# A change to a kernel

A Trainium2 kernel in raw Bass. Each change is traced through the code before it is run; then its result is given, and at the end why.

## The inputs

From the reference program:

~~~python
D_MODEL = 1024
BATCH = 1
SEQ = 2048
DEPTH = 2
DEC_BATCH = 8
DEC_SEQ = 4
PAST_LEN = 2048
PAGE_SIZE = 128
FOX_HEAD_DIM = 128
FOX_HEADS = D_MODEL // FOX_HEAD_DIM
FOX_WIDTH = FOX_HEADS * FOX_HEAD_DIM
Q_BLOCK = 128
N_MEM = 256
X_HEADS = 4
X_HEAD_DIM = 128
X_WIDTH = X_HEADS * X_HEAD_DIM
POOL_WINDOWS = (2, 4, 8, 16)
POOL_GROUPS = len(POOL_WINDOWS)
POOL_WIDTH = D_MODEL
POOL_GC = POOL_WIDTH // POOL_GROUPS
POOL_HIST = max(POOL_WINDOWS) - 1
BRANCH_WIDTH = FOX_WIDTH + X_WIDTH
FOX_IN = 3 * FOX_WIDTH + FOX_HEADS + X_WIDTH + BRANCH_WIDTH
POOL_IN = POOL_WIDTH + X_WIDTH + BRANCH_WIDTH
EPS = 1e-6
kernel_name = 'hybrid_fox_pool_memxattn_step'
_drawn_inputs = setup_inputs
def setup_inputs(seed: int = 0) -> dict:
    key = jax.random.key(seed)
    ks = jax.random.split(key, 20)
    f32 = jnp.float32
    n_pages = PAST_LEN // PAGE_SIZE
    n_used = DEC_BATCH * n_pages
    n_pool = n_used + (n_used + 3) // 4
    def nrm(k, shape, s=1.0):
        return s * jax.random.normal(k, shape, f32)
    page_table = jax.random.permutation(ks[9], n_pool)[:n_used].reshape(DEC_BATCH, n_pages).astype(jnp.int32)
    return {
        'x_prompt': nrm(ks[0], (BATCH, SEQ, D_MODEL)),
        'x_sample': nrm(ks[1], (DEC_BATCH, DEC_SEQ, D_MODEL)),
        'mem_prompt': nrm(ks[2], (BATCH, N_MEM, D_MODEL)),
        'cache_fox_k': nrm(ks[3], (n_pool, PAGE_SIZE, FOX_HEADS, FOX_HEAD_DIM)),
        'cache_fox_v': nrm(ks[4], (n_pool, PAGE_SIZE, FOX_HEADS, FOX_HEAD_DIM)),
        'cache_fox_logf': jax.nn.log_sigmoid(nrm(ks[5], (n_pool, PAGE_SIZE, FOX_HEADS)) + 4.0),
        'cache_mem_k': nrm(ks[6], (DEPTH, DEC_BATCH, N_MEM, X_HEADS, X_HEAD_DIM)),
        'cache_mem_v': nrm(ks[7], (DEPTH, DEC_BATCH, N_MEM, X_HEADS, X_HEAD_DIM)),
        'state_pool': nrm(ks[8], (DEC_BATCH, POOL_HIST, POOL_WIDTH)),
        'page_table': page_table,
        'norm_pre': 1.0 + nrm(ks[10], (DEPTH, D_MODEL), 0.1),
        'norm_post': 1.0 + nrm(ks[11], (DEPTH, D_MODEL), 0.1),
        'mem_norm': 1.0 + nrm(ks[12], (DEPTH, D_MODEL), 0.1),
        'w_mem_kv': nrm(ks[13], (DEPTH, D_MODEL, 2 * X_WIDTH), D_MODEL ** -0.5),
        'fox_w_in': nrm(ks[14], (D_MODEL, FOX_IN), D_MODEL ** -0.5),
        'fox_b_f': nrm(ks[15], (FOX_HEADS,), 0.01),
        'pool_w_in': nrm(ks[16], (D_MODEL, POOL_IN), D_MODEL ** -0.5),
        'pool_w_group': nrm(ks[17], (POOL_GROUPS, POOL_GC, POOL_GC), POOL_GC ** -0.5),
        'pool_scale': 1.0 + nrm(ks[18], (POOL_WIDTH,), 0.1),
        'w_out': nrm(ks[19], (DEPTH, BRANCH_WIDTH, D_MODEL), BRANCH_WIDTH ** -0.5),
    }
def setup_inputs(seed=0):
    import zlib
    import numpy as np
    out = dict(_drawn_inputs(seed))
    spreads = {}
    factors = {'fox_b_f': 21.467}
    for name, (base, spread) in spreads.items():
        noise = np.random.default_rng([zlib.crc32(name.encode()), seed]).standard_normal(out[name].shape)
        drawn = base * np.exp(spread * noise) if base else spread * noise
        out[name] = jnp.asarray(drawn.astype(out[name].dtype))
    for name, factor in factors.items():
        out[name] = (out[name] * factor).astype(out[name].dtype)
    return out
~~~

## The kernel

This version passes the check below. Parts that the changes do not touch are left out, as marked.

~~~python
from contextlib import ExitStack
import concourse.bass as bass
from concourse import mybir
from concourse.alu_op_type import AluOpType as ALU
F32 = mybir.dt.float32
F32R = mybir.dt.float32r
BF16 = mybir.dt.bfloat16
I32 = mybir.dt.int32
ACT = mybir.ActivationFunctionType
AX = mybir.AxisListType
ds = bass.ds
P = 128
# ... lines 13 to 15 left out
NQ = SEQ // P
DB, TN = 8, 4
NS = DB * TN
# ... lines 19 to 21 left out
FH, XH, HD = 8, 4, 128
XW = XH * HD
BW = D + XW
# ... lines 25 to 46 left out
def make_constants(nc, stack):
# ... lines 48 to 70 left out
    return dict(ident=ident, ones=ones, ones_r=ones_r, ident_b=ident_b, mask_b=mask_b), Work(1, [(0, 1)], dict(pool=pool, pe=pe))
class Work:
    def __init__(self, steps, plan, programs):
        self.steps, self.plan, self.programs = steps, plan, programs
    def due(self, at):
        for (a0, n0), (a1, n1) in zip(self.plan, self.plan[1:]):
            if at < a1:
                return n0 + max(0, int((n1 - n0) * (at - a0) / (a1 - a0)))
        return self.plan[-1][1]
# ... lines 80 to 101 left out
class Half:
    def __init__(self, states, chunks, stores, ready, token_outs=None):
        self.states, self.chunks, self.stores, self.ready, self.token_outs = states, chunks, stores, ready, token_outs
def project_pass(nc, tag, const, banks, w, halves, columns, zT, bufs, rows, works, past_gates=None):
# ... lines 106 to 122 left out
    with ExitStack() as s:
# ... lines 124 to 238 left out
        def _(dve):
            beside = Beside(works, "dve", dve)
            def split(t):
# ... lines 242 to 250 left out
            split(0)
            beside.advance(0)
            for t in range(1, FIRST):
                split(t)
            for n, t, ch, part, q, at in slots():
                if part is not None:
                    continue
                if opens(n, q) is not None:
                    split(opens(n, q))
# ... lines 260 to 262 left out
        def _(pe):
            beside = Beside(works, "pe", pe)
            beside.advance(0)
            for n, t, ch, part, q, at in slots():
# ... lines 267 to 281 left out
                if q == 0 and t % N0 == 0:
                    half(t).ready(pe, ch)
# ... lines 284 to 319 left out
def prompt_gates(nc, stack, room, const, bank, zT, f_row, bias_f, lf_prompt, cT, plan, ready, freed=()):
# ... lines 321 to 334 left out
    def sp(sp):
        for i in range(STEPS):
            if i == 0:
                for sem, v in freed:
                    sp.wait_ge(sem, v)
                ready(sp)
# ... lines 341 to 378 left out
        for i in range(STEPS):
            if i == 2:
                dve.wait_ge(f_in, 32)
                dve.wait_ge(abs_d, 1)
                nc.vector.tensor_scalar(fT[:, :], fT[:, :], b_col[:, :], 0.0, ALU.add, ALU.min).then_inc(low_d, 1)
            if i == 5:
                dve.wait_ge(low_d, 1)
                dve.wait_ge(log_d, 1)
                nc.vector.tensor_sub(fT[:, :], fT[:, :], mag[:, :]).then_inc(sub_d, 1)
            if i == 6:
                dve.wait_ge(tr_d, 1)
                nc.vector.tensor_copy(lf[:, :, :], bank[:, 0:NQ * FH].rearrange("p (n h) -> p n h", h=FH)).then_inc(lf_d, 1)
                dve.wait_ge(lf_d, 1)
                dve.wait_ge(zer, 2)
                nc.vector.tensor_copy(pad[0][:, Z:, :], lf[:, :, :]).then_inc(scan_d, 1)
            if i == 7:
                for n, step in enumerate((1, 2, 4, 8)):
                    dve.wait_ge(scan_d, n + 1)
                    nc.vector.tensor_add(pad[(n + 1) % 2][:, Z:, :], pad[n % 2][:, Z:, :],
                                         pad[n % 2][:, Z - step:Z - step + NQ, :]).then_inc(scan_d, 1)
            yield
    def pe(pe):
        for i in range(STEPS):
            if i == 6:
                pe.wait_ge(sub_d, 1)
                for n in range(NQ):
                    last = nc.tensor.transpose(bank[:, n * FH:(n + 1) * FH], fT[:, n * P:(n + 1) * P], ident[0:FH, 0:FH])
                last.then_inc(tr_d, 1)
            if ROUND0 <= i < ROUND0 + ROUNDS:
                r = i - ROUND0
                if r == 0:
                    pe.wait_ge(scan_d, 5)
                    pe.wait_ge(tri, 2)
                else:
                    pe.wait_ge(row_d, r)
                for m in range(4):
                    n = 4 * r + m
                    out = bank[0:FH, m * P:(m + 1) * P]
                    nc.tensor.matmul(out, lf[:, n, :], upto[:, :], start=True, stop=False)
                    last = nc.tensor.matmul(out, pad[0][:, Z - 1 + n, :], ones[:, :], start=False, stop=True)
                last.then_inc(ct_d, 1)
            yield
    return Work(STEPS, plan, dict(sp=sp, pool=pool, pe=pe, act=act, dve=dve))
def fox_attention(nc, const, banks, zT, cT, bT, v_out, staging, output):
    ident, ones_r, ident_b, mask_b = (const[n] for n in ("ident", "ones_r", "ident_b", "mask_b"))
    QB, NB, LAG, CK = 2, 3, 2, 4
    QW, CC = QB * P, 512
    NCH = NQ // QB
    NS_, NJ = FH * NQ, FH * NCH
    pieces = [(q + 4) // 4 for q in range(NQ)] * FH
    first = [sum(pieces[:n]) for n in range(NS_ + 1)]
    S_BANKS, T_BANKS = banks[0:4], banks[4:6]
    OUT = [(banks[6 + n][:, 0:QW], banks[6 + n][:, QW:2 * QW]) for n in range(2)]
    with ExitStack() as s:
        c = Core(nc, s, "fa")
        raws = [staging[:, n, :].rearrange("p (u c) -> p u c", u=2) for n in range(2)]
        q_hi, q_lo = (c.sb(n, [P, SEQ], F32R) for n in ("q_hi", "q_lo"))
        k_hi, k_lo = (c.sb(n, [P, 2, SEQ], F32R) for n in ("k_hi", "k_lo"))
        v = c.sb("v", [P, 2, SEQ])
        c_bc, decay = c.sb("c_bc", [P, SEQ]), c.sb("decay", [P, SEQ])
        sc = c.sb("sc", [P, NB, SEQ])
        pT = c.sb("pT", [P, 2, NQ, QW])
        gate, mix = c.sb("gate", [P, 2, QW]), c.sb("mix", [P, 2, QW])
        mx, nm = c.sb("mx", [P, NB, 4]), c.sb("nm", [P, NB])
        rs, rr = c.sb("rs", [P, 2, QB]), c.sb("rr", [P, 2, QB])
        dg = c.sb("dg", [P, QB, P])
        dg_hi, dg_lo = (c.sb(n, [P, QB, P], F32R) for n in ("dg_hi", "dg_lo"))
        raw_in = [[c.sem(f"{n}_loaded{u}") for u in range(2)] for n in "qk"]
        v_in = [[c.sem(f"v{u}_loaded{ch}") for ch in range(CK)] for u in range(2)]
        hi_d, lo_d = [c.sem(f"{n}_hi_done") for n in "qk"], [c.sem(f"{n}_lo_done") for n in "qk"]
        c_in, dec_d = c.sem("c_loaded"), c.sem("decay_ready")
        g_in, mix_out = ([c.sem(f"{n}{u}") for u in range(2)] for n in ("gate_loaded", "mix_stored"))
        last_head = NCH * (FH - 1)
        def output_ready(sp):
            sp.wait_ge(mix_out[last_head % 2], 16 * (last_head // 2 + 1))
            for n in range(2):
                sp.wait_ge(lo_d[n], CK * FH)
        s_done, s_used, nm_d, p_done = (c.sem(n) for n in ("scores_done", "scores_used", "maxima_ready", "exp_done"))
        t_done, tc_d, rr_d = (c.sem(n) for n in ("p_transposed", "pT_copied", "row_inverse_ready"))
        dg_d, dgl_d, r_done, o_done = (c.sem(n) for n in ("diagonals_made", "diagonals_split", "inverse_spread", "pv_done"))
# ... lines 459 to 465 stand in the diff
                yield (x, x if x < NS_ else None, x - LAG if LAG <= x < NS_ + LAG else None,
                       divmod(x - LAG - QB, QB) if LAG + QB <= x < NS_ + LAG + QB else None,
                       pair(LAG), pair(LAG + 2 * QB))
        def splits(x):
            if x < 0:
                return [(n, 0, ch) for ch in range(CK) for n in range(2)] if x == -1 else []
            out = []
            for n in range(2):
                h, rest = divmod(x - 4 - n, NQ)
                if rest % 4 == 0 and 1 <= h + 1 < FH:
                    out.append((n, h + 1, rest // 4))
            return out
        def part(n, h, ch):
            cols = slice(CC * ch, CC * (ch + 1))
            return (slice(None), cols) if n == 0 else (slice(None), h % 2, cols)
        def parts(qs, qt):
            return max(pieces[qs] if qs is not None else 0, pieces[qt] if qt is not None else 0)
        @block.sync
        def _(sp):
            def load(n, h, ch):
                i = CK * h + ch
                if i >= 2:
                    sp.wait_ge(lo_d[n], i - 1)
                src = zT[n * D + h * P:n * D + (h + 1) * P, CC * ch:CC * (ch + 1)]
                sp.dma_start(raws[n][:, i % 2, :], src).then_inc(raw_in[n][i % 2], 16)
            def load_v(h, ch):
                if h >= 2:
                    sp.wait_ge(o_done, NCH * (h - 1))
                to = v[:, h % 2, CC * ch:CC * (ch + 1)].rearrange("p (n d) -> p n d", d=P)
                src = v_out[4 * ch:4 * ch + 4, :, h:h + 1, :].rearrange("n p o d -> p n (o d)")
                sp.dma_start(to, src).then_inc(v_in[h % 2][ch], 16)
            def decays(h):
                if h:
                    sp.wait_ge(dec_d, CK * h)
                sp.dma_start(c_bc[:, :], cT[h, :].partition_broadcast(P)).then_inc(c_in, 16)
            def gates(J):
                h, j = divmod(J, NCH)
                if J >= 2:
                    sp.wait_ge(mix_d, J - 1)
                sp.dma_start(gate[:, J % 2, :], zT[3 * D + XW + h * P:3 * D + XW + (h + 1) * P, QW * j:QW * (j + 1)]).then_inc(g_in[J % 2], 16)
            def store(J):
                h, j = divmod(J, NCH)
                sp.wait_ge(mix_d, J + 1)
                sp.dma_start(bT[h * P:(h + 1) * P, QW * j:QW * (j + 1)], mix[:, J % 2, :]).then_inc(mix_out[J % 2], 16)
            for n in range(2):
                load(n, 0, 0)
            decays(0)
            load_v(0, 0)
            for ch in range(1, CK):
                for n in range(2):
                    load(n, 0, ch)
                load_v(0, ch)
            for ch in range(2):
                for n in range(2):
                    load(n, 1, ch)
            for ch in range(CK):
                load_v(1, ch)
            for J in range(2):
                gates(J)
            beside = Beside(ahead, "sp", sp)
            for x, qs, qt, product, jr, jm in steps():
                for n, h, ch in splits(x - 1) if x else []:
                    i = CK * h + ch + 2
                    if i < CK * FH:
                        load(n, i // CK, i % CK)
                if qs is not None and qs % NQ == NQ - 2 and qs // NQ + 1 < FH:
                    decays(qs // NQ + 1)
                h, ch = divmod(x - LAG - 2 * QB - 1, NQ)
                if 1 <= h < FH - 1 and ch % 2 == 0 and ch // 2 < CK:
                    load_v(h + 1, ch // 2)
                if jm is not None:
                    store(jm)
                    if jm + 2 < NJ:
                        gates(jm + 2)
                beside.advance(x)
            beside.rest()
            for u in range(2):
                sp.wait_ge(mix_out[u], 16 * NJ // 2)
        @block.gpsimd
        def _(pool):
            def split(n, h, ch):
# ... lines 547 to 550 left out
            for n, h, ch in splits(-1):
                if n:
                    split(n, h, ch)
            for x, qs, qt, _, J, jm in steps():
                if J is not None:
                    pool.wait_ge(rr_d, J + 1)
                    nc.gpsimd.tensor_tensor(dg[:, :, :], ident[:, :].unsqueeze(1).broadcast_to([P, QB, P]),
                                            rr[:, J % 2, :].unsqueeze(2).broadcast_to([P, QB, P]), ALU.mult).then_inc(dg_d, 1)
# ... lines 559 to 565 left out
                for n, h, ch in splits(x):
                    if n:
                        split(n, h, ch)
        @block.tensor
        def _(pe):
            for x, qs, qt, product, _, _ in steps():
                n_parts = max(1, parts(qs, qt))
                for p in range(n_parts):
# ... lines 574 to 591 left out
                    if product is not None:
                        J, half = product
                        h, j = divmod(J, NCH)
                        n_keys = QB * (j + 1) // 2
# ... lines 596 to 598 left out
                        for n in (n_keys * half + y for y in shared):
                            if n == 0:
                                if J >= 2:
                                    pe.wait_ge(mix_d, J - 1)
                                pe.wait_ge(tc_d, first[QB * (J + 1)])
                            if n % 4 == 0:
                                pe.wait_ge(v_in[h % 2][n // 4], 16 * (h // 2 + 1))
                            c0 = max(0, n - QB * j) * P
                            last = nc.tensor.matmul(OUT[J % 2][0][:, c0:QW], v[:, h % 2, n * P:(n + 1) * P], pT[:, J % 2, n, c0:QW],
                                                    start=(n == 0), stop=(n == QB * (j + 1) - 1))
                            if n == QB * (j + 1) - 1:
# ... lines 610 to 625 left out
        def _(act):
            def split(n, h, ch):
# ... lines 628 to 634 left out
            for n, h, ch in splits(-1):
                split(n, h, ch)
            beside = Beside(ahead, "act", act)
            for x, qs, qt, _, _, _ in steps():
                if qt is not None:
                    q, J = qt % NQ, qt // QB
                    for p in range(pieces[qt]):
                        g, a = first[qt] + p, qt % QB
# ... lines 643 to 648 left out
                if qs is not None:
                    J, w = qs // QB, (qs % NQ + 1) * P
# ... lines 651 to 653 left out
                    nc.scalar.activation(sc[:, qs % NB, 0:w], sc[:, qs % NB, 0:w], ACT.Exp, bias=nm[:, qs % NB:qs % NB + 1],
                                         accum_out=rs[:, J % 2, qs % QB:qs % QB + 1]).then_inc(p_done, 1)
                for n, h, ch in splits(x):
                    split(n, h, ch)
# ... lines 658 to 660 left out
        def _(dve):
            def split(n, h, ch):
# ... lines 663 to 667 left out
            for n, h, ch in splits(-1):
                if n == 0:
                    split(n, h, ch)
            n_dec = 0
            beside = Beside(ahead, "dve", dve)
            for x, qs, qt, _, jr, jm in steps():
# ... lines 674 to 703 left out
                if jr is not None:
                    dve.wait_ge(p_done, QB * (jr + 1))
# ... lines 706 to 708 left out
                for n, h, ch in splits(x):
                    if n == 0:
                        split(n, h, ch)
                beside.advance(x)
            beside.rest()
def memory_rows(nc, stack, room, tag, const, banks, mem, layers, plan):
# ... lines 715 to 729 left out
    wh_d, wl_d, k_d, ev = (c.sem(n) for n in ("w_hi_done", "w_lo_done", "k_done", "copied"))
# ... lines 731 to 838 left out
    return Work(len(steps), plan, dict(sp=sp, pe=pe, act=act, dve=dve)), [(out, 16 * NT * len(layers)) for out in out_d]
def norm_rows(nc, stack, room, tag, const, banks, tiles, hold, gain, plan):
# ... lines 841 to 930 left out
    return Work(STEPS, plan, dict(sp=sp, pe=pe, act=act, dve=dve)), lambda pe, n: pe.wait_ge(lo_d, 2 * n)
def memory_attention(nc, stack, room, tag, const, banks, zT, xq_row, gate_row, bT, k_mem, v_mem, plan, ready, freed=()):
    ident = const["ident"]
    NT = NM // P
    NCH, NU, NPAIR = NQ // 4, XH * NQ // 4, XH * NQ // 2
# ... lines 936 to 965 left out
    def sp(sp):
        for i, pair, tr, u_q, u_g, u_o, u_m, u_s in steps():
# ... lines 968 to 972 left out
            for U in ([0, 1] if i == 0 else [u_q] if u_q is not None and u_q >= 2 else []):
                h, cols = at(U)
                if U == NU // 2:
                    ready(sp)
# ... lines 977 to 1122 left out
    return Work(STEPS, plan, dict(sp=sp, pool=pool, pe=pe, act=act, dve=dve)), [(m, 16 * NU // 2) for m in mix_out]
def memory_sample(nc, stack, room, tag, const, banks, zT, q_row, gate_row, bT, k_mem, v_mem, plan, ready, freed=()):
# ... lines 1125 to 1146 left out
    def sp(sp):
        row = lambda r0: zT[r0:r0 + XW, cols].rearrange("(h p) n -> p h n", p=P)
        for i in range(STEPS):
            if i == 0:
                for sem, v in freed:
                    sp.wait_ge(sem, v)
                ready(sp)
# ... lines 1154 to 1174 left out
    def pe(pe):
        for i in range(STEPS):
# ... lines 1177 to 1191 left out
            if b is not None:
                pe.wait_ge(k_in[b % 2], 16 * (b // 2 + 1))
                for t, copied in enumerate((ka_d, kv_d)):
                    if b:
                        pe.wait_ge(copied, b)
# ... lines 1197 to 1272 left out
                dve.wait_ge(s_done, b + 1)
                nc.vector.tensor_reduce(nm[:, b:b + 1], S_BANK[b % 2], axis=AX.X, op=ALU.max, negate=True).then_inc(nm_d, 1)
            b = batch(i, 2)
            if b is not None:
                dve.wait_ge(p_d, b + 1)
                nc.vector.reciprocal(rr[:, b:b + 1], rs[:, b:b + 1]).then_inc(rr_d, 1)
            yield
    return Work(STEPS, plan, dict(sp=sp, pool=pool, pe=pe, act=act, dve=dve)), [(out_d, 16)]
class Output:
    NK, T, WR, BR = BW // P, NQ + 1, 3, 3
    def __init__(self, nc, stack, tag, bT, w, gain, x_prompt, x_sample, y_prompt, y_sample, kept):
        self.nc, self.stack, self.bT, self.w, self.gain, self.kept = nc, stack, bT, w, gain, kept
        self.tiles = [(t * P, P, x_prompt[t * P:(t + 1) * P, :], y_prompt[t * P:(t + 1) * P, :]) for t in range(NQ)]
        self.tiles.append((SEQ, NS, x_sample, y_sample))
        c = self.c = Core(nc, stack, tag)
        self.w_in = [c.sem(f"w_loaded{u}") for u in range(self.WR)]
        self.b_in, self.x_in, self.y_out = ([c.sem(f"{n}{u}") for u in range(2)] for n in ("b_loaded", "x_loaded", "y_stored"))
        self.g_in, self.whi_d, self.wlo_d, self.bhi_d, self.blo_d = (c.sem(n) for n in (
            "gain_loaded", "w_hi_done", "w_lo_done", "b_hi_done", "b_lo_done"))
        self.mm, self.sq_d, self.ms_d, self.rt_d, self.ri_d = (c.sem(n) for n in (
            "multiplied", "sumsq_done", "meansq_done", "root_done", "rinv_done"))
        self.yn_d, self.yx_d = c.sem("y_normed"), c.sem("y_ready")
        self.order = [("b", 0), ("w", 0), ("b", 1)] + [("w", k) for k in range(1, self.NK)] + [("b", 2)]
        self.early = self.order[:2 + kept] if kept else []
        self.ahead_loads = self.order[:2 + kept + self.WR] if kept else []
        self.w_raw = c.sb("w_raw", [P, self.WR, D])
        self.b_raw = [c.sb("b_raw0", [P, self.NK, P])]
        self.w_parts, self.b_parts = [], []
        if kept:
            self.w_parts.append([c.sb(f"{n}_kept", [P, kept, D], F32R) for n in ("w_hi", "w_lo")])
            self.b_parts += [[c.sb(f"{n}{u}", [P, self.NK, P], F32R) for n in ("b_hi", "b_lo")] for u in range(2)]
    def allocate(self):
        c = self.c
        self.w_parts.append([c.sb(n, [P, self.NK - self.kept, D], F32R) for n in ("w_hi", "w_lo")])
        self.b_parts += [[c.sb(f"{n}{u}", [P, self.NK, P], F32R) for n in ("b_hi", "b_lo")] for u in range(len(self.b_parts), self.BR)]
        self.b_raw.append(c.sb("b_raw1", [P, self.NK, P]))
        self.x, self.y = c.sb("x", [P, 2, D]), c.sb("y", [P, 2, D])
        self.g_bc = c.sb("g_bc", [P, D])
        self.ss, self.st = c.sb("ss", [P, 2, 2]), c.sb("st", [P, 2, 4])
    def weights(self, k):
        if k < self.kept:
            return [t[:, k, :] for t in self.w_parts[0]]
        return [t[:, k - self.kept, :] for t in self.w_parts[-1]]
    def slot(self, t):
        return 0 if self.kept and t == 1 else t % 2
    def loads(self, t):
        return sum(1 for n in range(t + 1) if self.slot(n) == self.slot(t))
    def load(self, sp, kind, n):
        if kind == "b":
            col, rows = self.tiles[n][0:2]
            same = [t for t in range(n) if self.slot(t) == self.slot(n)]
            if same:
                sp.wait_ge(self.blo_d, same[-1] + 1)
            sp.dma_start(self.b_raw[self.slot(n)][:, :, 0:rows],
                         self.bT.rearrange("(k p) n -> p k n", p=P)[:, :, col:col + rows]).then_inc(self.b_in[self.slot(n)], 16)
        else:
            if n >= self.WR:
                sp.wait_ge(self.wlo_d, n - self.WR + 1)
            sp.dma_start(self.w_raw[:, n % self.WR, :], self.w[n * P:(n + 1) * P, :]).then_inc(self.w_in[n % self.WR], 16)
    def high(self, act, kind, n):
        nc = self.nc
        if kind == "b":
            rows = self.tiles[n][1]
            act.wait_ge(self.b_in[self.slot(n)], 16 * self.loads(n))
            if n >= self.BR:
                act.wait_ge(self.mm, 2 * (n - self.BR) + 2)
            nc.scalar.copy(self.b_parts[n % self.BR][0][:, :, 0:rows], self.b_raw[self.slot(n)][:, :, 0:rows]).then_inc(self.bhi_d, 1)
        else:
            act.wait_ge(self.w_in[n % self.WR], 16 * (n // self.WR + 1))
            nc.scalar.copy(self.weights(n)[0], self.w_raw[:, n % self.WR, :]).then_inc(self.whi_d, 1)
    def low(self, dve, kind, n):
        nc = self.nc
        if kind == "b":
            rows = self.tiles[n][1]
            hi, lo = self.b_parts[n % self.BR]
            dve.wait_ge(self.bhi_d, n + 1)
            nc.vector.tensor_tensor(lo[:, :, 0:rows], self.b_raw[self.slot(n)][:, :, 0:rows], hi[:, :, 0:rows].bitcast(F32),
                                    ALU.subtract).then_inc(self.blo_d, 1)
        else:
            hi, lo = self.weights(n)
# ... lines 1353 to 1373 stand in the diff
        x, y, g_bc, ss, st = self.x, self.y, self.g_bc, self.ss, self.st
        x_in, y_out, g_in, wlo_d, blo_d = self.x_in, self.y_out, self.g_in, self.wlo_d, self.blo_d
        mm, sq_d, ms_d, rt_d, ri_d, yn_d, yx_d = self.mm, self.sq_d, self.ms_d, self.rt_d, self.ri_d, self.yn_d, self.yx_d
        block = self.stack.enter_context(nc.Block())
        def bank(t, half):
            return banks[2 * (t % 4) + half]
        @block.sync
        def _(sp):
            for kind, n in self.order[len(self.ahead_loads):]:
                self.load(sp, kind, n)
            sp.dma_start(g_bc[:, :], self.gain.partition_broadcast(P)).then_inc(g_in, 16)
            for t, (col, rows, src, dst) in enumerate(tiles):
                if t >= 2:
                    sp.wait_ge(yx_d, t - 1)
                    p_rows, p_dst = tiles[t - 2][1], tiles[t - 2][3]
                    sp.dma_start(p_dst, y[0:p_rows, t % 2, :]).then_inc(y_out[t % 2], 16)
                sp.dma_start(x[0:rows, t % 2, :], src).then_inc(x_in[t % 2], 16)
                if t + 3 < T:
                    self.load(sp, "b", t + 3)
            for t in (T - 2, T - 1):
                sp.wait_ge(yx_d, t + 1)
                sp.dma_start(tiles[t][3], y[0:tiles[t][1], t % 2, :]).then_inc(y_out[t % 2], 16)
            for u in range(2):
                sp.wait_ge(y_out[u], 16 * len(tiles[u::2]))
        @block.tensor
        def _(pe):
            def products(t, half, k):
                cols = slice(half * 512, (half + 1) * 512)
                bh, bl = (b[:, k, :] for b in self.b_parts[t % BR])
                w_hi, w_lo = (wk[:, cols] for wk in self.weights(k))
                nc.tensor.matmul(bank(t, half)[:, :], bh, w_hi, start=(k == 0), stop=False)
                nc.tensor.matmul(bank(t, half)[:, :], bl, w_hi, start=False, stop=False)
                last = nc.tensor.matmul(bank(t, half)[:, :], bh, w_lo, start=False, stop=(k == NK - 1))
                if k == NK - 1:
                    last.then_inc(mm, 1)
            for k in range(NK):
                pe.wait_ge(wlo_d, k + 1)
                for t in range(2):
                    if k == 0:
                        pe.wait_ge(blo_d, t + 1)
                    for half in range(2):
                        products(t, half, k)
            for t in range(2, T):
                pe.wait_ge(blo_d, t + 1)
                for half in range(2):
                    if t >= 4:
                        pe.wait_ge(yn_d, 2 * (t - 4) + half + 1)
                    for k in range(NK):
                        products(t, half, k)
        @block.scalar
        def _(act):
            for kind, n in self.order[len(self.early):]:
                self.high(act, kind, n)
            for t, (col, rows, _, _) in enumerate(tiles):
                u = t % 2
                if t >= 2:
                    act.wait_ge(y_out[u], 16 * (t // 2))
                for half in range(2):
                    act.wait_ge(mm, 2 * t + half + 1)
                    nc.scalar.activation(y[0:rows, u, half * 512:(half + 1) * 512], bank(t, half)[0:rows, :], ACT.Square,
                                         accum_out=ss[0:rows, u, half:half + 1]).then_inc(sq_d, 1)
                act.wait_ge(ms_d, 2 * t + 2)
                nc.scalar.activation(st[0:rows, u, 2:3], st[0:rows, u, 1:2], ACT.Sqrt).then_inc(rt_d, 1)
                if t + 3 < T:
                    self.high(act, "b", t + 3)
        @block.vector
        def _(dve):
            for kind, n in self.order[len(self.early):]:
                self.low(dve, kind, n)
            dve.wait_ge(g_in, 16)
            for t, (col, rows, _, _) in enumerate(tiles):
                u = t % 2
                dve.wait_ge(sq_d, 2 * t + 2)
                nc.vector.tensor_tensor(st[0:rows, u, 0:1], ss[0:rows, u, 0:1], ss[0:rows, u, 1:2], ALU.add).then_inc(ms_d, 1)
                dve.wait_ge(ms_d, 2 * t + 1)
                nc.vector.tensor_scalar(st[0:rows, u, 1:2], st[0:rows, u, 0:1], 1.0 / D, EPS, ALU.mult, ALU.add).then_inc(ms_d, 1)
                dve.wait_ge(rt_d, t + 1)
                nc.vector.reciprocal(st[0:rows, u, 3:4], st[0:rows, u, 2:3]).then_inc(ri_d, 1)
                dve.wait_ge(ri_d, t + 1)
                for half in range(2):
# ... lines 1454 to 1459 left out
                if t + 3 < T:
                    self.low(dve, "b", t + 3)
def sample_gates(nc, stack, room, const, banks, zT, f_row, bias_f, past, lf_sample, sufT, cnew, plan, ready, freed):
# ... lines 1463 to 1465 left out
    after = c.sb("after", [P, P])
# ... lines 1467 to 1469 left out
    f, mag, low, b_col = c.sb("f", [FH, NS]), c.sb("mag", [FH, NS]), c.sb("low", [FH, NS]), c.sb("b_col", [FH, 1])
# ... lines 1471 to 1477 left out
    def sp(sp):
        for i in range(STEPS):
            if i == 0:
                for sem, v in freed:
                    sp.wait_ge(sem, v)
                ready(sp)
# ... lines 1484 to 1520 left out
    def dve(dve):
        for i in range(STEPS):
            if i == 1:
                dve.wait_ge(f_in, 32)
                nc.vector.tensor_scalar(low[:, :], f[:, :], b_col[:, :], 0.0, ALU.add, ALU.min).then_inc(low_d, 1)
                dve.wait_ge(low_d, 1)
                dve.wait_ge(act_d, 3)
                nc.vector.tensor_sub(f[:, :], low[:, :], mag[:, :]).then_inc(lf_d, 1)
# ... lines 1529 to 1569 left out
    return Work(STEPS, plan, dict(sp=sp, pool=pool, pe=pe, act=act, dve=dve)), [(out_d, 16 * (2 + TN))]
def sample_fox(nc, stack, room, const, banks, zT, gate_row, bT, cache_k, cache_v, page_table, sufT, cnew, v_new, plan, ready, tokens_ready, freed):
# ... lines 1572 to 1623 left out
    def sp(sp):
        row = lambda r0: zT[r0:r0 + D, cols].rearrange("(h p) n -> p h n", p=P)
        for i in range(STEPS):
            s = i - LEAD
            if i == 0:
# ... lines 1629 to 1631 left out
                ready(sp)
# ... lines 1633 to 1692 left out
    def pe(pe):
        for i in range(STEPS):
# ... lines 1695 to 1725 left out
            if 0 <= s < NPG:
                pe.wait_ge(k_in[s % KR], 16 * (s // KR + 1))
                for n, copied in enumerate((ka_d, kv_d)):
                    if s:
                        pe.wait_ge(copied, s)
# ... lines 1731 to 1835 left out
    return Work(STEPS, plan, dict(sp=sp, pool=pool, pe=pe, act=act, dve=dve)), [(out_d, 16)]
def pool_mixing(nc, stack, tag, const, banks, zT, state, w_group, scale, bT, state_prompt, state_sample, plan, first_ready, u_ready, gate_ready, freed):
# ... lines 1838 to 1866 left out
    before = [sum(levels[:n]) for n in range(NU + 1)]
# ... lines 1868 to 2099 left out
    return Work(STEPS, plan, dict(sp=sp, pool=pool, pe=pe, act=act, dve=dve))
def decoder_step(nc, ins, outs):
# ... lines 2102 to 2108 left out
    def scratch(name, shape):
        return nc.dram_tensor(name, shape, F32, kind="Internal").ap()
# ... lines 2111 to 2116 left out
    with ExitStack() as s:
# ... lines 2118 to 2126 left out
        def norms(l, stack, room, xp, xs, states0, states1, plan, freed=()):
# ... lines 2128 to 2130 left out
            work, done = norm_rows(nc, stack, room, f"n{l}", const, banks[2:8], tiles, NQ // 2 + 1, norm_pre[l], plan)
            need = [-(-(at + width) // P) for at, width in CHUNKS[0]]
            return work, lambda pe, ch: done(pe, need[ch]), lambda pe, ch: done(pe, len(tiles))
        def prompt_rows(stack, room, plan):
            return memory_rows(nc, stack, room, "mk", const, banks[2:8], mem_prompt.rearrange("a m d -> (a m) d"),
                               [(mem_norm[l], w_mem_kv[l], *mems[l]) for l in range(2)], plan)
        def sample_memory(l, stack, room, z, q_row, gate_row, plan, ready, freed=()):
            def page(cache):
                return lambda b: cache[l][b].rearrange("t h d -> t (h d)")
            return memory_sample(nc, stack, room, f"sm{l}", const, banks[2:8], z, q_row, gate_row, bT,
                                 page(cache_mem_k), page(cache_mem_v), plan, ready, freed)
        def prompt_memory(l, stack, room, z, q_row, gate_row, plan, ready, freed=()):
            return memory_attention(nc, stack, room, f"ma{l}", const, banks[2:8], z, q_row, gate_row, bT, *mems[l], plan, ready, freed)
        def columns(col0, row0, n, func):
            return [(col0 + i * P, row0 + i * P, func, P, None) for i in range(n)]
        with ExitStack() as s0:
# ... lines 2147 to 2155 left out
            def heads_out(half):
                parts = [(0, 4, P), (4 * P, 4, P)] + ([] if half else [(HALF, 1, NS)])
                block0 = half * NQ // 2
                return parts, dict(k=(block0, fox_k_p, fox_k_s), v=(block0, fox_v_p, fox_v_s))
# ... lines 2160 to 2219 left out
def kernel(**inputs):
# ... lines 2221 to 2225 left out
    for name in _INS:
        a = _np.ascontiguousarray(inputs[name])
        arrays[f"in_{name}"] = a
        ins.append(nc.dram_tensor(f"in_{name}", a.shape, mybir.dt.from_np(a.dtype), kind="ExternalInput").ap())
    outs = [nc.dram_tensor(f"out_{i}", shape, F32, kind="ExternalOutput").ap() for i, shape in enumerate(_OUTS)]
# ... lines 2231 to 2233 left out
~~~

## The check

Each version is built for the chip and then run in the instruction-level simulator with its race detector on. The run must end, and the outputs must be finite and agree with the reference within bounds. A version can fail by a data race, a semaphore race, a deadlock, NaN or inf, wrong values, a read of memory that it has not written, or a refusal by the build. The simulator fills memory that was never written with NaN and refuses most reads of bytes that still belong to an earlier tile. The race detector takes semaphore waits and drains, with what follows from them, as order. Queue order serves between TensorE's matmuls and transposes, except in the row-tile case below; on another engine it does not order a compute instruction's write after an earlier compute instruction's read, whatever the distance. It also counts as data races, when nothing orders them, two engines on one PSUM bank and 32-partition quadrant, reads included; two matmuls from different row tiles of one tiling mode into one bank and quadrant; and two Pool instructions in which different Q7 cores both read or both write the same 16 partitions, the cores being counted from each operand's start partition. A wait on an engine's compute instruction covers its earlier compute instructions. Most reads of SBUF or PSUM bytes last written under another tensor's name are refused, padding included.

## Change 1, to the kernel above

~~~diff
--- before.py
+++ after.py
@@ -459,7 +459,7 @@
         gr_d, mix_d = c.sem("gate_scaled"), c.sem("mix_ready")
         block = s.enter_context(nc.Block())
         his, los = (q_hi, k_hi), (q_lo, k_lo)
-        ahead = [output.ahead([(NS_ - 9, 0), (NS_ + LAG + 2 * QB, len(output.early))], output_ready)]
+        ahead = [output.ahead([(NS_ - 9, 1), (NS_ + LAG + 2 * QB, 6)], output_ready)]
         def steps():
             for x in range(NS_ + LAG + 2 * QB + 1):
                 pair = lambda lag: (x - lag) // QB if x >= lag and (x - lag) % QB == 0 and (x - lag) // QB < NJ else None
@@ -1353,21 +1353,28 @@
             dve.wait_ge(self.whi_d, n + 1)
             nc.vector.tensor_tensor(lo, self.w_raw[:, n % self.WR, :], hi.bitcast(F32), ALU.subtract).then_inc(self.wlo_d, 1)
     def ahead(self, plan, ready):
+        b0, b1, w = ("b", 0), ("b", 1), [("w", k) for k in range(self.kept + self.WR)]
+        loaded = {0: [b0, w[0], w[1], w[2]], 3: [b1, w[3]], 4: [w[4]]}
+        copied = {1: [b0, w[0]], 2: [w[1]], 4: [b1]}
+        split = {2: [b0, w[0]], 3: [w[1]], 5: [b1]}
         def sp(sp):
-            ready(sp)
-            for i in range(len(self.early)):
-                for kind, n in self.ahead_loads[i:i + 1] if i + 1 < len(self.early) else self.ahead_loads[i:]:
+            for i in range(6):
+                if i == 0:
+                    ready(sp)
+                for kind, n in loaded.get(i, []):
                     self.load(sp, kind, n)
                 yield
         def act(act):
-            for kind, n in self.early:
-                self.high(act, kind, n)
+            for i in range(6):
+                for kind, n in copied.get(i, []):
+                    self.high(act, kind, n)
                 yield
         def dve(dve):
-            for kind, n in self.early:
-                self.low(dve, kind, n)
+            for i in range(6):
+                for kind, n in split.get(i, []):
+                    self.low(dve, kind, n)
                 yield
-        return Work(len(self.early), plan, dict(sp=sp, act=act, dve=dve))
+        return Work(6, plan, dict(sp=sp, act=act, dve=dve))
     def run(self, banks):
         nc, tiles, NK, T, BR = self.nc, self.tiles, self.NK, self.T, self.BR
         self.allocate()
~~~

### Trace

1. The diff, hunk by hunk.
   - `fox_attention`: the plan of `output.ahead` goes from `[(NS_ - 9, 0), (NS_ + LAG + 2 * QB, len(output.early))]` to `[(NS_ - 9, 1), (NS_ + LAG + 2 * QB, 6)]`. It touches when each step of that work is due; `output_ready` is still passed.
   - `Output.ahead`, tables: `loaded`, `copied` and `split` give the steps for b0, b1, w0 to w4. They touch `b_raw[0]`, `w_raw` slots 0 to 2, the kept weight parts, `b_parts[0]` and `b_parts[1]`, and `b_in`, `w_in`, `bhi_d`, `whi_d`, `blo_d`, `wlo_d`.
   - `sp`: `ready(sp)` moves inside `i == 0`, and there are six yields.
   - `act`, `dve`: tables replace `self.early`, and the step count of `Work` is 6.
   - No new tile, bank, shape or semaphore appears.

2. Set of transfers. The old order is `[("b", 0), ("w", 0), ("b", 1)]`, then w1 onwards; `early` is its first `2 + kept` entries and `ahead_loads` its first `2 + kept + WR`. The tables copy b0, w0, w1, b1, which are four entries, so they match `early` for kept = 2. They load b0, b1, w0 to w4, seven entries, equal to `2 + 2 + 3`. The value of `kept` is set in a left-out line; `w[4]` exists only for kept of at least 2. For kept = 2, `run` continues at `order[4:]` = w2 on act and dve and at `order[7:]` on sp, so nothing is lost or repeated.

3. Counts after the reorder. Does w1 before b1 break a semaphore value? Act does b0, w0, w1, b1, so `bhi_d` counts 1, 2 in b order and `whi_d` counts 1, 2 in w order. Dve follows the same order, and `low` waits `bhi_d >= n + 1` or `whi_d >= n + 1`. The two families have separate semaphores, so swapping b1 with w1 alters no value. This closes.

4. Raw buffer reuse. Loading b1 goes to `slot(1)` = 0 with kept, and `load` waits `blo_d >= 1`, which is the low part of b0. That subtraction itself waited for `bhi_d >= 1`, so both readers of `b_raw[0]` are covered. The load of w3 goes to slot 0 after `wlo_d >= 1`, and w4 to slot 1 after `wlo_d >= 2`; each follows the last reader of its slot. The load of b1 increments `b_in[0]` to 32, and `high` waits `16 * loads(1)` = 32. The load of b1 is issued only after b0 was consumed, so two DMAs on `b_in[0]` are never in flight together. This closes too.

5. Could the new step order itself make a cycle? Step 3 on sp waits for step 2 on dve, which waits for step 1 on act, which waits for step 0 on sp. Step 4 on sp (w4) needs step 3 on dve, which needs step 2 on act and the w1 load of step 0. Act's step 4 needs b1 from step 3 on sp, and dve's step 5 needs act's step 4. Every dependence points to an earlier step, so no cycle arises once step 0 has run.

6. When does step 0 run? `due` reads: `if at < a1: return n0 + max(0, int((n1 - n0) * (at - a0) / (a1 - a0)))`. Constants: `NQ` = 16, `FH` = 8, so `NS_` = 128; `QB` = 2, `LAG` = 2. The plan becomes `[(119, 1), (134, 6)]`.
   - at = 0: 0 < 134, the term is int(5 * -119 / 15) = -39, clamped to 0, so the result is 1.
   - at = 60: -19, clamped, result 1.
   - at = 119: 1. At 122: 2. At 133: 1 + 4 = 5. At 134: 6.
   With the old plan the first value was 0 until x = 123, since 4 * (at - 119) / 15 reaches 1 only there. The new plan therefore declares step 0 due at x = 0 and not at 119.

7. Might the caller hold the work back before a0? The body of `Beside` is left out. The printed part leans one way: the clamp `max(0, ...)` matters only for `at < a0`, so `due` is written to be asked before the plan begins and then to answer n0. `Work(1, [(0, 1)], ...)` likewise uses the number as a cumulative count of steps. Nothing printed gates on `plan[0][0]`.

8. What does step 0 do on sp? It calls `ready(sp)`, that is `output_ready`. `last_head = NCH * (FH - 1)` = 8 * 7 = 56, so it waits `mix_out[0] >= 16 * 29` = 464, and then `lo_d[n] >= CK * FH` = 32 for both n. `mix_out[0]` is incremented by `store(J)` for even J: 0, 2, ..., 56 are exactly 29 stores of 16. Those stores are issued by the sp queue itself, under `if jm is not None: store(jm)`.

9. Where does sp stand at that point? Before the loop it has issued the head 0 loads, two chunks of head 1, `load_v` for heads 0 and 1, and `gates` 0 and 1. At x = 0, `jm = pair(6)` is None, so no store is issued; then `beside.advance(x)` with x = 0 runs step 0. The first store is `jm = 0` at x = 6, and J = 56 is stored at x = 6 + 112 = 118. Sp would stand at x = 0 waiting for increments that it issues itself from x = 6 to x = 118. `lo_d >= 32` also needs all 32 chunks per operand, and `load` for chunk 6 on (head 1, chunk 2) follows in the same loop.

10. Can another engine free it? Only `store` in the sp program increments `mix_out`. The other engines run on with head 0 and part of head 1, but dve and pe soon lack further gates and chunks: `gates(jm + 2)` and `decays(1)` are also behind the blocked wait. All engines come to rest. An engine's own stream runs in order, so a wait at the head of it holds all that follows.

11. With the old plan the same wait was met at x = 123 at the earliest, after store 56 at x = 118. Placing `ready(sp)` under `i == 0` is not what changes this, since the old generator also reached `ready` at its first step. On act and dve step 0 is empty, so the early due value does no harm there.

12. Weighing. Steps 2 to 5 leave the tables sound for kept = 2. The one fault is the plan's first count of 1, which makes the wait of `output_ready` come at x = 0 on the queue that must issue the awaited stores. It holds on every schedule, save if the unseen `Beside` refuses work before a0, which the clamp in `due` speaks against. The forecast is a hang, with sp stuck on `mix_out[0]` in `fox_attention`.

Verdict before the run: it deadlocks (chance of passing: 7 in 100).

### Result

The version deadlocked.

~~~text
DeadlockException: Deadlock detected!
simulate(): machine quiescent with 42 timeline(s) still parked — deadlock:
  core 0 I-18861: parked on SemWait { wait: SyncWait { sync_type: semaphore, id: 141, ant_name: Some("mix_stored0_fa"), wait_mode: sem_ge_imm, wait_value: Some(464), wait_reg: None }, receive_overhead_ns: 0 }
  core 0 I-19338: parked on SemWait { wait: SyncWait { sync_type: semaphore, id: 149, ant_name: Some("row_inverse_ready_fa"), wait_mode: sem_ge_imm, wait_value: Some(5), wait_reg: None }, receive_overhead_ns: 35 }
  core 0 I-20084: parked on SemWait { wait: SyncWait { sync_type: semaphore, id: 144, ant_name: Some("scores_used_fa"), wait_mode: sem_ge_imm, wait_value: Some(19), wait_reg: None }, receive_overhead_ns: 29 }
~~~

## Trying a fix

Steps 6 to 9 found this: I-18861 is sp parked in `output_ready` at x = 0, on `mix_stored0_fa` for 464 = 16 * 29. The waits on `row_inverse_ready_fa` for 5 and `scores_used_fa` for 19 follow from it; three of 42 timelines are printed.

~~~diff
--- before.py
+++ after.py
@@ -460,5 +460,5 @@
         block = s.enter_context(nc.Block())
         his, los = (q_hi, k_hi), (q_lo, k_lo)
-        ahead = [output.ahead([(NS_ - 9, 1), (NS_ + LAG + 2 * QB, 6)], output_ready)]
+        ahead = [output.ahead([(0, 0), (NS_ - 9, 1), (NS_ + LAG + 2 * QB, 6)], output_ready)]
         def steps():
             for x in range(NS_ + LAG + 2 * QB + 1):
~~~

`due` now gives 0 up to x = 118 and 1 at x = 119, after store 56 was issued and after the last splits at x = 112 and 113. Later counts stay as the change set them: steps at 122, 125, 128, 131 and 134, each waiting only on earlier ones. The tables were never exercised, and `kept` = 2 and the body of `Beside` remain likely readings, so a hidden fault is the remaining risk. Chance of passing: 88 in 100.

The patched version passed the check.

The run confirms that leading with `(0, 0)` cures the fault, with no added order: from x = 119 the counts are the change's own, so nothing of it is given up except the early wait. `(NS_ - 9, 0)` alone would also mend it, with step 0 then due at x = 122. The body of `Beside` stays unprinted, so how it uses the counts of `due` is inferred, and the patched version was not run on a chip.

## Why change 1 failed

The deciding rule comes from the code: on one queue a wait must not precede the instructions that alone satisfy it. Before the change the plan's first count was 0 at `NS_ - 9`, so step 0, with `ready`, came due only at x = 123, after the last store it counts. The same point with a count of 1 holds nothing back, because `due` gives that count for every earlier x too. A chip would hang too; the Trainium skill's page on debugging hangs lists unsatisfiable waits as a cause.

The trace in hindsight. The forecast of a deadlock was right. Steps 6, 8 and 9 decided it.

Step 10 is false in naming chunks as what is missed; `decays(1)` does stand behind the wait, but it is due only at x = 14, which the other engines do not reach. Its "part of head 1" holds only for the splits of that head's first two chunks, loaded before the loop. Pool is parked on `row_inverse_ready_fa` at 5, which is J = 4, and the wait for 19 on `scores_used_fa`, if it counts pieces, is for query block 10 (the 19th to 21st pieces): both lie in head 0, whose chunks were all loaded beforehand. The input withheld first is likely `gates(2)`, issued only after `store(0)`.

Step 7 guessed at the left-out `Beside`, and the deadlock settles that doubt: nothing there holds the work back before the plan's first point. Steps 2 and 12 assume `kept` = 2, set in a left-out line, and the pass of the patched version bears it out. A smaller value would make `w[4]` fail when the kernel is built. With a larger one `run` would start its weight splits after w2, `wlo_d` would never reach `NK`, and the tensor engine would wait for ever.

To carry over. When a change rewrites a schedule of cumulative step counts, evaluate it at the earliest loop index as well as at its first listed point, and check that a wait it releases on a queue does not precede that queue's own instructions that satisfy it.
